# A change to a kernel

A Trainium2 kernel in raw Bass for eight cores. Each change is traced through the code before it is run; then its result is given, and at the end why.

## The inputs

From the reference program:

~~~python
D_MODEL = 1024
BATCH = 1
SEQ = 512
DEPTH = 1
HEAD_DIM = 64
ATTN_SCALE = HEAD_DIM ** -0.5
NSA_HEADS = 8
NSA_KV = 2
NSA_REP = NSA_HEADS // NSA_KV
NSA_WIDTH = NSA_HEADS * HEAD_DIM
CMP_LEN = 32
CMP_STRIDE = 16
CMP_HIDDEN = 256
SEL_LEN = 64
SEL_TOPN = 8
NSA_WINDOW = 512
SWA_HEADS = 8
SWA_KV = 2
SWA_REP = SWA_HEADS // SWA_KV
SWA_WIDTH = SWA_HEADS * HEAD_DIM
SWA_WINDOW = 128
Q_BLOCK = 128
D_FF = 2816
FFN_RES = 0.5
RMS_EPS = 1e-6
NEG_INF = -1e30
SEL_BONUS = 1e4
IN_SIZES = (NSA_WIDTH, 2 * NSA_KV * HEAD_DIM, 2 * NSA_KV * HEAD_DIM, 2 * NSA_KV * HEAD_DIM,
            3 * NSA_HEADS, SWA_WIDTH, 2 * SWA_KV * HEAD_DIM, 2 * D_MODEL)
IN_WIDTH = NSA_WIDTH + 6 * NSA_KV * HEAD_DIM + 3 * NSA_HEADS + SWA_WIDTH + 2 * SWA_KV * HEAD_DIM + 2 * D_MODEL
kernel_name = "hybrid_nsa_swa_sink_macaron_adaln"
_drawn_inputs = setup_inputs
def setup_inputs(seed: int = 0) -> dict:
    key = jax.random.key(seed)
    ks = jax.random.split(key, 25)
    L, D = DEPTH, D_MODEL
    def nrm(k, shape, scale):
        return jax.random.normal(k, shape, jnp.float32) * scale
    return {
        "x": nrm(ks[0], (BATCH, SEQ, D), 1.0),
        "c": nrm(ks[1], (BATCH, D), 1.0),
        "w_ada": nrm(ks[2], (L, D, 9 * D), D ** -0.5),
        "b_ada": nrm(ks[3], (L, 9 * D), 0.01),
        "g_ffn1": 1.0 + nrm(ks[4], (L, D), 0.02),
        "w1_gate": nrm(ks[5], (L, D, D_FF), D ** -0.5),
        "w1_up": nrm(ks[6], (L, D, D_FF), D ** -0.5),
        "w1_down": nrm(ks[7], (L, D_FF, D), D_FF ** -0.5),
        "g_mix": 1.0 + nrm(ks[8], (L, D), 0.02),
        "w_in": nrm(ks[9], (L, D, IN_WIDTH), D ** -0.5),
        "cmp_pos_k": nrm(ks[10], (L, CMP_LEN, HEAD_DIM), 0.1),
        "cmp_w1_k": nrm(ks[11], (L, CMP_LEN, HEAD_DIM, CMP_HIDDEN), (CMP_LEN * HEAD_DIM) ** -0.5),
        "cmp_w2_k": nrm(ks[12], (L, CMP_HIDDEN, HEAD_DIM), CMP_HIDDEN ** -0.5),
        "cmp_pos_v": nrm(ks[13], (L, CMP_LEN, HEAD_DIM), 0.1),
        "cmp_w1_v": nrm(ks[14], (L, CMP_LEN, HEAD_DIM, CMP_HIDDEN), (CMP_LEN * HEAD_DIM) ** -0.5),
        "cmp_w2_v": nrm(ks[15], (L, CMP_HIDDEN, HEAD_DIM), CMP_HIDDEN ** -0.5),
        "sinks": nrm(ks[16], (L, SWA_KV, SWA_REP), 1.0),
        "w_up_a": nrm(ks[17], (L, NSA_WIDTH, D), NSA_WIDTH ** -0.5),
        "w_up_b": nrm(ks[18], (L, SWA_WIDTH, D), SWA_WIDTH ** -0.5),
        "w_out": nrm(ks[19], (L, D, D), D ** -0.5),
        "g_ffn2": 1.0 + nrm(ks[20], (L, D), 0.02),
        "w2_gate": nrm(ks[21], (L, D, D_FF), D ** -0.5),
        "w2_up": nrm(ks[22], (L, D, D_FF), D ** -0.5),
        "w2_down": nrm(ks[23], (L, D_FF, D), D_FF ** -0.5),
        "g_final": 1.0 + nrm(ks[24], (D,), 0.02),
    }
def setup_inputs(seed=0):
    import zlib
    import numpy as np
    out = dict(_drawn_inputs(seed))
    spreads = {}
    factors = {'b_ada': 4.536,
     'g_ffn1': 6.8,
     'g_mix': 7.871,
     'cmp_pos_k': 8.0,
     'cmp_pos_v': 33.032,
     'g_ffn2': 7.691,
     'g_final': 8.091,
     'sinks': 8.0}
    for name, (base, spread) in spreads.items():
        noise = np.random.default_rng([zlib.crc32(name.encode()), seed]).standard_normal(out[name].shape)
        drawn = base * np.exp(spread * noise) if base else spread * noise
        out[name] = __import__('jax').numpy.asarray(drawn.astype(out[name].dtype))
    for name, factor in factors.items():
        out[name] = (out[name] * factor).astype(out[name].dtype)
    return out
~~~

## The kernel

This version passes the check below. Parts that the changes do not touch are left out, as marked.

~~~python
import math
from contextlib import ExitStack
import numpy as np
import concourse.bass as bass
from concourse import mybir
F32 = mybir.dt.float32
F32R = mybir.dt.float32r
I32 = mybir.dt.int32
ALU = mybir.AluOpType
ACT = mybir.ActivationFunctionType
AX = mybir.AxisListType
CORES = 8
P = 128
D = 1024
DT = D // P
T = 512
QT = T // P
OWN = T // CORES
OWN0 = T - OWN
FF = 2816
FT = FF // P
GROUPS = FT // 2
DH = 64
HEADS = 8
KV = 2
REP = HEADS // KV
PAIRS = HEADS // 2
CMP_LEN, CMP_STRIDE = 32, 16
NCB = T // CMP_STRIDE
HID_C = 256
# ... lines 31 to 37 left out
X_TILES = 2
HT = T // 2
V_G, V_SLOPE, V_SINK, V_FLAG = 72, 104, 108, 112
V_END = 113
B_ALL, B_SWA, B_CMP = 0, T, T + 2 * P
# ... lines 43 to 49 left out
FIRST = 4
FIRST_W = FIRST * 2 * P
SLICES = 5
# ... lines 53 to 56 left out
K_TILES = ["kc", "vc", "ks", "kw", "kb"]
KTS = len(K_TILES)
CH = 512
# ... lines 60 to 62 left out
SLOTS = 14
def block_names(name, words):
    return [f"{name}_{i}" for i in range(words // SLOT)]
CW1 = {c: block_names(f"cw1_{c}", CMP_LEN // 2 * HID_C) for c in "kv"}
Q = block_names("q", DT * 2 * CH)
GM = [block_names(f"gate_{c}", DT * D) for c in "ab"]
UP = [block_names(f"up_{c}", REP * D) for c in "ab"]
OUT = block_names("out", DT * D)
GU = [block_names(f"gu{c}", DT * 2 * chunk_width(c)) for c in range(CHUNKS)]
DN = [block_names(f"dn{c}", chunk_width(c) // P * D) for c in range(CHUNKS)]
STREAM = Q + GM[0] + [n for both in zip(CW1["k"], CW1["v"]) for n in both] + GM[1] + UP[0] + UP[1] + OUT + GU[0]
# ... lines 74 to 101 stand in the diff
    n = [0]
    def step(by=1):
        n[0] += by
        return n[0]
    return step
def split_terms(hi_a, lo_a, hi_b, lo_b):
    return ((hi_a, hi_b), (lo_a, hi_b), (hi_a, lo_b))
def allocate(nc, ctx):
# ... lines 110 to 112 left out
    def at(name, shape, dt, kb):
        return nc.alloc_sbuf_tensor_at(name, shape, dt, offset=base + int(kb * 1024))
# ... lines 115 to 119 left out
    k.at, k.sem = at, sem
    k.bank = [ctx.enter_context(nc.psum_tensor(f"bank{i}", [P, 512], F32)) for i in range(8)]
# ... lines 122 to 136 left out
    k.fac = at("factor", [P, 4, PAIRS], F32, 49.875)
# ... lines 138 to 140 left out
    k.idF = at("identF", [P, P], F32, 50.5)
    k.cw2 = at("cmp_w2", [P, 2, 2, DH], F32, 51)
# ... lines 143 to 153 left out
    k.hidh = at("f1_hid_hi", [P, 4, T], F32R, 106)
    k.hidl = at("f1_hid_lo", [P, 4, T], F32R, 114)
    k.sil = at("f1_sil", [P, 2, T], F32, 122)
    k.hid = at("f1_hid", [P, 2, T], F32, 126)
    k.ada = at("ada_ring", [P, ADA_RING, D], F32, 130)
    k.cbc = at("c_broadcast", [P, D], F32, 146)
# ... lines 160 to 170 stand in the diff
    k.sq1 = at("sq1", [P, 4, T], F32, 90)
    k.sum1 = at("sq1_sum", [P, T], F32, 98)
    k.y1 = [at(f"y1_{j}", [P, T], F32, kb) for j, kb in enumerate((106, 108, 110))]
# ... lines 174 to 180 stand in the diff
    k.blk = at("cmp_blocks", [P, 2, CMP_LEN // 2, KV, NCB], F32, 142)
    k.ge = at("gelu", [P, 4, HID_C], F32, 122)
# ... lines 183 to 195 stand in the diff
    k.rows = at("rows_before_transpose", [P, HALF], F32, 11)
    k.mgT = at("merged_T", [P, QT, 2, OWN], F32, 13)
    k.sil2 = at("f2_sil", [OWN, 2, CH], F32, 122)
    k.hid2 = at("f2_hid", [OWN, 2, CH], F32, 126)
    k.hidT2 = at("f2_hid_T", [P, 2, CH // P, OWN], F32, 130)
    k.sq = at("own_squares", [P, DT, OWN], F32, 132)
    k.xn = at("own_xn", [P, DT, OWN], F32, 134)
    k.out = at("own_out", [P, DT, OWN], F32, 136)
    k.hg = at("own_h_gained", [P, DT, OWN], F32, 138)
    k.slot = [at(f"stream_slot{j}", [P, SLOT], F32, kb)
              for j, kb in enumerate(PLACE_KB)]
    return k
def norm_buffers(k, sq, total, y, ss, bc):
    s, at = Record(), k.at
    s.sq = at("sq2", [P, 4, HT], F32, sq)
    s.sum = at("sq_sum2", [P, HT], F32, total)
    s.y = [at(f"y2_{j}", [P, HT], F32, kb) for j, kb in enumerate(y)]
    s.s_sq, s.s_sum, s.s_sqmm, s.s_chain = (k.sem(f"n2_{x}") for x in ("sq", "sum", "sqmm", "chain"))
    s.s_rstd, s.s_bc, s.s_y = (k.sem(f"n2_{x}") for x in ("rstd", "bc", "y"))
    s.s_uh, s.s_ul = (k.sem(f"n2_{x}") for x in ("uh", "ul"))
    s.ss, s.bc = [k.bank[i] for i in ss], [k.bank[i] for i in bc]
    return s
OWN_HALF, PAST_HALF = 0, 1
def tokens_of(half):
    return slice(HT, T) if half == OWN_HALF else slice(0, HT)
def norm_scalar_square(k, s, act, t, half):
# ... lines 222 to 225 left out
    k.nc.scalar.activation(s.sq[:, t % 4], k.hT[:, t, tokens_of(half)], ACT.Square).then_inc(s.s_sq, 1)
# ... lines 227 to 246 left out
        mm = k.nc.tensor.matmul(s.bc[half][:, q * P:(q + 1) * P], k.rstd[:, column:column + 1].to_broadcast([P, P]),
                                k.idF[:, :], start=True, stop=True)
# ... lines 249 to 267 left out
def norm_power(k, pool, mean, rstd, ready, n, done):
    pool.wait_ge(ready, n)
    parts, cols = rstd.shape
    k.nc.gpsimd.tensor_tensor(rstd, mean, k.minus_half[0:parts, 0:cols], ALU.pow).then_inc(done, 1)
def split_hi(k, act, hi, raw, done):
    k.nc.scalar.activation(hi, raw, ACT.Copy).then_inc(done, 1)
def split_lo(builder, lo, raw, hi, done):
    builder.tensor_tensor(lo, raw, hi.bitcast(F32), ALU.subtract).then_inc(done, 1)
def build(nc, a):
    with ExitStack() as ctx:
        k = allocate(nc, ctx)
        S = k.sem
        bank = k.bank
        n2 = k.norm2
        s_vec, s_c, s_consts, s_idf, s_ones = S("vec_in"), S("c_in"), S("consts_in"), S("identity_in"), S("ones_set")
# ... lines 283 to 290 left out
        s_slice_in = [S(f"first_or_early_slot_in{j}") for j in range(SLICES)]
        s_slice_hi, s_slice_lo, s_step = S("first_hi"), S("first_lo"), S("first_step")
        bank_ss1, bank_bc1 = bank[7], bank[6]
        s_mod1, s_mod = S("mod1_ready"), S("mod_ready")
        pair = lambda name: [S(f"f1_{name}{s}") for s in range(2)]
        s_raw_gu, s_gu_hi, s_gu_lo = pair("gu_in"), pair("gu_hi"), pair("gu_lo")
        s_gate, s_up, s_sil = pair("gate"), pair("up"), pair("silu")
        s_hid, s_hid_hi, s_hid_lo = pair("hid"), pair("hid_hi"), pair("hid_lo")
# ... lines 299 to 306 stand in the diff
            return before + sum(signal_of(place) == first for place in PLACE[:i + 1])
        s_used = S("slot_used")
        s_k, s_k_out, s_v, s_v_out = S("k_projected"), S("k_copied"), S("v_projected"), S("v_copied")
        s_uo, s_ho = S("u_own"), S("h_own")
        s_blk = S("cmp_blocks")
        s_q_out, s_qT, s_qT_out = S("q_copied"), S("q_turned"), S("qT_copied")
        s_gn, s_gn_out = S("nsa_gates_projected"), S("nsa_gates")
        s_gx, s_th, s_ge, s_geT, s_geT_out = (S(x) for x in ("gelu_x", "gelu_tanh", "gelu", "gelu_turned",
                                                             "geluT_copied"))
        s_c2, s_c2_out = S("cmp_out"), S("cmp_copied")
        BR = ("kw", "ks", "kb", "kc")
        s_sc, s_add, s_max = S("scores"), S("scores_biased"), S("scores_maximum")
        s_exp, s_fac, s_p = S("exp"), S("factor"), S("weighted")
        upto = lambda b, p=PAIRS: PAIRS * BR.index(b) + p
# ... lines 321 to 339 left out
        def wait_product(eng, name):
            eng.wait_ge(s_used, item[name] + 1)
        def wait_weights(pe, name):
            i = item[name]
            pe.wait_ge(s_slot[PLACE[i]], 16 * loads_until(i))
        GLAST = GROUPS - 1
        EARLY_KEYS = 6
# ... lines 347 to 353 stand in the diff
        K_DONE = {"kb": 1, "kc": 2, "vc": 3, "ks": 4, "kw": 5}
        ada_of_group = [[], [], list(range(ADA_GATE, ADA_GATE + ADA_PER_GROUP))]
# ... lines 356 to 361 stand in the diff
        def gu_parts(g, s):
            return [x[:, s] for x in k.gu]
        def dn_parts(g):
# ... lines 365 to 376 left out
        def copy_pT(copy, b, p):
            g, pr = p // 2, p % 2
            n, rows = key_tiles(b), NCB if b == "kc" else P
            src = bank[5 + turned[b, p] % 2][0:rows, 0:n * P].rearrange("k (t c) -> k t c", t=n)
            cols = slice(pr * P, (pr + 1) * P)
# ... lines 382 to 389 left out
        with nc.Block() as block:
            @block.sync
            def _(sp):
# ... lines 393 to 405 left out
                def load_dn(g):
                    if g == GLAST:
                        sp.wait_ge(s_up[0], GROUPS)
                        sp.wait_ge(s_dn_hi, 2 * g)
                    elif g == 0:
                        sp.wait_ge(s_ss1, 1)
                    elif g == 1:
                        sp.wait_ge(s_up[1], 2)
                    elif g == 2:
                        sp.wait_ge(s_dn_mm, DT)
                    else:
                        sp.wait_ge(s_dn_mm, DT * g)
# ... lines 418 to 420 left out
                def load_stream(i):
                    j = PLACE[i]
                    if FREED_BY[i]:
                        sp.wait_ge(s_used, FREED_BY[i])
                    elif j == ADA_A:
                        sp.wait_ge(s_ada_used, len(ADA_ORDER))
                    elif j == 0:
                        sp.wait_ge(s_up[0], GROUPS)
                    elif j == U_A:
                        if i < P_FIRST:
                            sp.wait_ge(s_up[1], GROUPS)
                        else:
                            sp.wait_ge(s_y, 1)
                    elif j == P_A:
                        sp.wait_ge(s_pT, turned["kw", PAIRS - 1])
                    elif j == P_B:
                        sp.wait_ge(s_pT, turned["ks", PAIRS - 1])
                    elif j == 2:
# ... lines 439 to 448 stand in the diff
                    tiles = slice(part * X_TILES, (part + 1) * X_TILES)
                    sp.dma_start(k.hT[:, tiles], a.xT[part]).then_inc(s_x[part], 16)
                for kt in range(DT):
                    load_ada(2 * kt)
                    load_ada(2 * kt + 1)
                    if kt == 0:
                        sp.dma_start(k.vec[:, :], a.vec).then_inc(s_vec, 16)
# ... lines 456 to 462 left out
                for g in range(2, GROUPS):
# ... lines 464 to 471 left out
                    if g == 2:
                        for dst, src in ((k.cw2[:, :, :, :], a.cw2), (k.cpos[:, :, :], a.cpos),
                                         (k.wgn[:, :, :], a.wgn), (k.tab[:, :], a.tab)):
                            sp.dma_start(dst, src).then_inc(s_consts, 16)
                    if g < GLAST:
                        load_gu(g + 1, 1)
# ... lines 478 to 484 stand in the diff
                        load_stream(0)
                    load_dn(g)
                for i in range(1, len(STREAM)):
                    load_stream(i)
                sp.wait_ge(s_h3, 3)
                sp.dma_start(a.out.rearrange("(t p) n -> p t n", p=P), k.out[:, :, :]).then_inc(s_store, 16)
                sp.wait_ge(s_store, 16)
            @block.gpsimd
            def _(pool):
                G = nc.gpsimd
                G.memset(k.ones_row[:, :], 1.0).then_inc(s_ones, 1)
                G.memset(k.ones[:, :], 1.0).then_inc(s_ones, 1)
                G.memset(k.minus_half[:, :], -0.5).then_inc(s_ones, 1)
                pool.wait_ge(s_ones, 3)
                norm_power(k, pool, k.mean[:, :], k.rstd[:, :], s_chain1, 1, s_rstd1)
                def power2(half):
                    cols = slice(half * HT // P, (half + 1) * HT // P)
                    norm_power(k, pool, k.mean[:, cols], k.rstd[:, cols], n2.s_chain, half + 1, n2.s_rstd)
                power2(OWN_HALF)
# ... lines 504 to 522 stand in the diff
                norm_power(k, pool, k.mean[0:OWN, 0:1], k.rstd[0:OWN, 0:1], n3.s_chain, 1, n3.s_rstd)
                pool.wait_ge(s_h3, 2)
                G.tensor_tensor(k.hg[:, :, :], k.ho[:, :, :], wide(k.vec[:, V_G + 3 * DT:V_G + 4 * DT]), ALU.mult)\
                    .then_inc(n4.s_u, 1)
                norm_power(k, pool, k.mean[0:OWN, 0:1], k.rstd[0:OWN, 0:1], n4.s_chain, 1, n4.s_rstd)
            @block.scalar
            def _(act):
                A = nc.scalar
                act.dma_start(k.idF[:, :], a.ident).then_inc(s_idf, 16)
# ... lines 532 to 540 left out
                def slice_hi(kt):
                    act.wait_ge(s_slice_in[kt % SLICES], (kt // SLICES + 1) * 16)
                    split_hi(k, act, k.first[1][:, kt % SLICES], k.first[0][:, kt % SLICES], s_slice_hi)
                def gu_hi(g, s):
                    act.wait_ge(s_raw_gu[s], (g - 1) * 16)
                    raw, hi, _ = gu_parts(g, s)
                    split_hi(k, act, hi, raw, s_gu_hi[s])
                def dn_hi(g):
                    raw, hi, _ = dn_parts(g)
                    if g == GLAST:
                        act.wait_ge(s_up[1], GROUPS)
# ... lines 552 to 589 left out
                for g in range(3, GROUPS):
# ... lines 591 to 594 left out
                    if g < GLAST:
                        gu_hi(g + 1, 0)
                    hid_hi(g, 1)
# ... lines 598 to 607 stand in the diff
                    norm_scalar_square(k, n2, act, t, half)
                for t in range(DT):
                    square2(OWN_HALF, t)
                for t in range(DT):
                    norm_high(k, n2, act, t, OWN_HALF)
# ... lines 613 to 616 left out
                act.wait_ge(s_dn_mm, DT * GROUPS + DT)
# ... lines 618 to 622 left out
                def keys_out(name):
                    act.wait_ge(s_k, K_DONE[name])
                    width = T if name != "kb" else HT
                    A.activation(k.kT[name][:, :], bank[K_BANK[K_TILES.index(name)]][:, 0:width], ACT.Copy).then_inc(s_k_out, 1)
                def values_out(tt):
                    act.wait_ge(s_v, V_ORDER.index(tt) + 1)
                    n = 2 if tt < 2 else 3
                    A.activation(k.v[:, tt, 0:n].rearrange("p b c -> p (b c)"), bank[V_BANK[tt]][:, 0:n * P],
                                 ACT.Copy).then_inc(s_v_out, 1)
                def merge_gate_out(x):
                    wait_product(act, GM[x][-1])
                    A.activation(k.gm[x][:, :], bank[GM_BANK[x]][:, :], ACT.Sigmoid).then_inc(s_gm_out, 1)
# ... lines 635 to 638 left out
                act.wait_ge(s_qT, 1)
                A.activation(k.qT[:, :, :, :].rearrange("p s m i -> p m s i"),
                             bank[3][:, :].rearrange("p (m s i) -> p m s i", m=REP, s=2), ACT.Copy).then_inc(s_qT_out, 1)
                keys_out("kw")
# ... lines 643 to 648 stand in the diff
                def exps(b, places=range(PAIRS)):
                    for n in places:
                        p = pair_order(b)[n]
                        act.wait_ge(s_max, upto(b, n + 1))
                        if b == "kb" and n == 0:
                            act.wait_ge(s_nmin, 1)
                        x = BR.index(b)
                        A.activation(k.s[b][:, p], k.s[b][:, p], ACT.Exp, bias=k.nmax[:, x, p:p + 1],
                                     accum_out=k.den[:, x, p:p + 1]).then_inc(s_exp, 1)
                    if b == "kb":
                        act.wait_ge(s_den, 1)
                        A.activation(k.sink_exp[:, :], k.sink_exp[:, :], ACT.Exp).then_inc(s_sexp, 1)
                def pT_out(b, pairs=range(PAIRS)):
                    for p in pairs:
                        act.wait_ge(s_pT, turned[b, p])
                        copy_pT(A.copy, b, p).then_inc(s_pT_out, 1)
# ... lines 665 to 685 stand in the diff
                for x in range(2):
                    act.wait_ge(s_y, x + 1)
                    A.activation(k.y[:, x].rearrange("p m i -> p (m i)"), bank[x][:, 0:2 * P], ACT.Copy)\
# ... lines 689 to 693 left out
                def rows_out(name, done):
                    wait_product(act, name)
                    for cols in row_halves:
                        A.activation(k.rows[:, cols], bank[6][:, cols], ACT.Copy).then_inc(done, 1)
                rows_out(OUT[-1], s_o_out)
                def own_squares(o, h_done):
                    for h in range(2):
                        act.wait_ge(h_done, h + 1)
                        tiles = slice(h * QT, (h + 1) * QT)
                        A.activation(k.sq[:, tiles], k.ho[:, tiles], ACT.Square).then_inc(o.s_sq, 1)
                own_squares(n3, s_h2)
                A.activation(k.warm[:, :], k.ones[:, :], ACT.Silu)
                for c in range(CHUNKS):
# ... lines 707 to 710 left out
                    A.activation(k.sil2[:, c % 2, 0:w], bank[2 + c % 2][0:OWN, 0:w], ACT.Silu).then_inc(s_sil2, 1)
# ... lines 712 to 718 left out
            def _(dve):
# ... lines 720 to 744 left out
                def slice_lo(kt):
                    dve.wait_ge(s_slice_hi, kt + 1)
                    raw, hi, lo = (x[:, kt % SLICES] for x in k.first)
                    split_lo(V, lo, raw, hi, s_slice_lo)
                def gu_lo(g, s):
                    dve.wait_ge(s_gu_hi[s], g - 1)
                    raw, hi, lo = gu_parts(g, s)
                    split_lo(V, lo, raw, hi, s_gu_lo[s])
                def dn_lo(g):
                    raw, hi, lo = dn_parts(g)
# ... lines 755 to 829 left out
                for g in range(3, GROUPS):
# ... lines 831 to 845 left out
                        add_down(g - 1, m)
                    if g < GLAST:
                        gu_lo(g + 1, 1)
# ... lines 849 to 855 stand in the diff
                        dve.wait_ge(s_mod, 3)
                        for x in (1, 2):
                            V.scalar_tensor_tensor(k.gain[:, x], k.mod[:, (3 * x + 1) * DT:(3 * x + 2) * DT], 1.0,
                                                   k.vec[:, V_G + x * DT:V_G + (x + 1) * DT], ALU.add, ALU.mult)
                        V.tensor_copy(k.gate[:, 1], k.mod[:, 5 * DT:6 * DT])
                        V.tensor_scalar(k.gate[:, 2], k.mod[:, 8 * DT:], 0.5, None, ALU.mult).then_inc(s_mod, 1)
                def add_last(half, m):
                    u, cols = half * DT + m, tokens_of(half)
                    dve.wait_ge(s_dn_mm, GLAST * DT + u + 1)
                    V.scalar_tensor_tensor(k.hT[:, m, cols], bank[LAST_BANKS[u % len(LAST_BANKS)]][:, 0:HT],
                                           k.gate[:, 0, m:m + 1], k.hT[:, m, cols], ALU.mult, ALU.add).then_inc(s_bank, 1)
                def mean2(half):
                    dve.wait_ge(n2.s_sqmm, half + 1)
# ... lines 869 to 881 left out
                dve.wait_ge(n2.s_bc, 1)
# ... lines 883 to 907 left out
                for c in range(2):
                    dve.wait_ge(s_k, K_DONE[K_TILES[c]])
                    for g in range(KV):
                        for par in range(2):
                            half = slice(par * DH, (par + 1) * DH)
                            dst, pos = k.blk[half, c, :, g], k.cpos[half, c]
                            rows = bank[c][g * DH:(g + 1) * DH, :]
# ... lines 915 to 943 left out
                def biased(b, places=range(PAIRS)):
                    i = BR.index(b)
                    lo, w = {"kw": (B_ALL, T), "ks": (B_ALL, T), "kb": (B_SWA, 2 * P), "kc": (B_CMP, NCB)}[b]
# ... lines 947 to 1039 left out
            def _(pe):
                M = nc.tensor.matmul
                def gate_up(g, s, kts, parts=(0, 1)):
                    _, hi, lo = gu_parts(g, s)
# ... lines 1044 to 1051 left out
                def down(g):
                    _, hi, lo = dn_parts(g)
# ... lines 1054 to 1068 left out
                def down_last(half, m):
                    _, hi, lo = k.dn_last
                    u, cols, w = half * DT + m, tokens_of(half), slice(m * P, (m + 1) * P)
# ... lines 1072 to 1118 left out
                def first_product(kt, f, part, j):
                    _, hi, lo = (x[:, kt % SLICES] for x in k.first)
# ... lines 1121 to 1123 left out
                tiles = [(f, part) for f in range(FIRST) for part in range(2)]
# ... lines 1125 to 1159 left out
                for m in range(DT):
                    if m == 2:
                        norm_tensor_sums(k, n2, pe, 0)
                    if m == 6:
# ... lines 1164 to 1186 stand in the diff
                    rows = slice(tt % 2 * P, (tt % 2 + 1) * P)
                    for kt in range(DT):
                        for j, (x, v) in enumerate(split_terms(k.u2h[half][:, kt, rows], k.u2l[half][:, kt, rows],
                                                               k.vhi[:, kt, 0:w], k.vlo[:, kt, 0:w])):
                            mm = M(bank[V_BANK[tt]][:, 0:w], x, v, start=(kt == 0 and j == 0),
                                   stop=(kt == DT - 1 and j == 2))
                    mm.then_inc(s_v, 1)
                def both_halves(out, x, w, n, first, last):
                    for h in range(2):
                        mm = M(out[h * OWN:(h + 1) * OWN, 0:n], x, w[:, h * n:(h + 1) * n], start=first, stop=last,
                               skip_group_check=True)
                    return mm
                def project(out, names, xs, n=CH, hook=None, hook_block=None):
                    per = SLOT // (2 * n)
                    for b, name in enumerate(names):
                        if hook and b == (hook_block or len(names) // 2):
                            hook()
                        wait_weights(pe, name)
                        here = xs[b * per:(b + 1) * per]
                        for j, x in enumerate(here):
                            i = b * per + j
                            mm = both_halves(out, x, weights(name)[:, j * 2 * n:(j + 1) * 2 * n], n, i == 0,
                                             i == len(xs) - 1)
                        mm.then_inc(s_used, 1)
                u_own = [k.uo[:, kt] for kt in range(DT)]
# ... lines 1212 to 1225 stand in the diff
                pe.wait_ge(s_q_out, 1)
# ... lines 1227 to 1239 stand in the diff
                mm.then_inc(s_gn, 1)
                def compress():
                    per = SLOT // HID_C
                    pe.wait_ge(s_k_out, 2)
# ... lines 1244 to 1252 left out
                def scores(b):
                    if b == "kw":
                        pe.wait_ge(s_qT_out, 1)
                        pe.wait_ge(s_v_out, 2)
                        pe.wait_ge(s_blk, 2)
                    elif b == "ks":
                        pe.wait_ge(s_add, upto("kw"))
                    elif b == "kb":
                        pe.wait_ge(s_add, upto("ks"))
                    else:
                        pe.wait_ge(s_c2_out, 1)
                    for pr in range(2):
                        for g in range(KV):
                            rows = slice(g * DH, (g + 1) * DH)
                            q = k.qT[rows, 1 if b == "kb" else 0, pr * 2:pr * 2 + 2].rearrange("p r i -> p (r i)")
                            keys_ = (k.kcT if b == "kc" else k.kT[b])[rows, :]
                            mm = M(scores_bank(b, g * 2 + pr), q, keys_, start=(pr == 0 or b in ("kw", "ks")), stop=True,
                                   skip_group_check=True)
                        if b in ("kw", "ks") or pr == 1:
                            mm.then_inc(s_sc, 2 if b in ("kw", "ks") else PAIRS)
                def turn(b):
                    n, rows = key_tiles(b), NCB if b == "kc" else P
                    for p in range(PAIRS):
                        i = turned[b, p]
                        pe.wait_ge(s_p, upto(b, p + 1))
                        if i == 2:
                            pe.wait_ge(s_gx, 1)
# ... lines 1280 to 1287 stand in the diff
                    n = key_tiles(b)
                    for t in range(n):
                        for g in range(KV):
                            cols = slice(g * DH, (g + 1) * DH)
                            if b == "kc":
                                v, p = k.vc[:, g], k.pT[b][:, g]
                            else:
                                v = k.v[:, t + QT - n, {"ks": 0, "kw": 1, "kb": 2}[b], cols]
                                p = k.pT[b][:, g, t]
                            mm = M(out[cols, 0:2 * P], v, p, start=(first and t == 0), stop=(last and t == n - 1),
                                   skip_group_check=True)
                    return mm
# ... lines 1300 to 1333 stand in the diff
                pe.wait_ge(s_add, upto("kc"))
                for x in range(2):
                    pe.wait_ge(s_y_out, x + 1)
                    project(bank[2 + x], UP[x], [k.y[:, x, m] for m in range(REP)])
# ... lines 1338 to 1345 left out
                project(bank[6], OUT, [k.mgT[:, t % QT, t // QT] for t in range(DT)],
                        hook=lambda: pe.wait_ge(s_mgT_out, 2), hook_block=1)
# ... lines 1348 to 1417 left out
def kernel(**inputs):
# ... lines 1419 to 1421 left out
    cols = lambda v: v.reshape(-1, P).T
    w_in = x["w_in"][0]
    at = {"qn": 0, "kc": 512, "vc": 640, "ks": 768, "vs": 896, "kw": 1024, "vw": 1152, "gn": 1280, "qs": 1304,
          "kb": 1816, "vb": 1944, "ga": 2072, "gb": 2072 + D}
    tiles = lambda w: w.reshape(-1, P, w.shape[-1])
# ... lines 1427 to 1450 left out
    shared = dict(
# ... lines 1452 to 1456 left out
        wk=np.stack([tiles(part(n, P)).transpose(1, 0, 2) for n in K_TILES], axis=1),
        wv=tiles(np.concatenate([part(n, P) for n in ("vs", "vw", "vb")], axis=1)).transpose(1, 0, 2),
        wgn=tiles(part("gn", 3 * HEADS)[:, gate_order]).transpose(1, 0, 2),
        cw2=np.stack([x[n][0].reshape(2, P, DH).transpose(1, 0, 2) for n in ("cmp_w2_k", "cmp_w2_v")], axis=1),
# ... lines 1461 to 1467 left out
    for core in range(CORES):
        table, flag = _tables(core)
        rolled = np.roll(x["x"][0], -OWN * (core + 1), axis=0)
        cores.append(dict(shared, xT=np.ascontiguousarray(rolled.T.reshape(DT // X_TILES, X_TILES, P, T).transpose(0, 2, 1, 3)),
                          tab=table, vec=np.ascontiguousarray(np.concatenate(vec + [flag, unused], axis=1))))
# ... lines 1473 to 1483 left out
~~~

## The check

Each version is built for the chip and then run in the instruction-level simulator with its race detector on. The run must end, and the outputs must be finite and agree with the reference within bounds. A version can fail by a data race, a semaphore race, a deadlock, NaN or inf, wrong values, a read of memory that it has not written, or a refusal by the build. The simulator fills memory that was never written with NaN and refuses most reads of bytes that still belong to an earlier tile. The race detector takes semaphore waits and drains, with what follows from them, as order. Queue order serves between TensorE's matmuls and transposes, except in the row-tile case below; on another engine it does not order a compute instruction's write after an earlier compute instruction's read, whatever the distance. It also counts as data races, when nothing orders them, two engines on one PSUM bank and 32-partition quadrant, reads included; two matmuls from different row tiles of one tiling mode into one bank and quadrant; and two Pool instructions in which different Q7 cores both read or both write the same 16 partitions, the cores being counted from each operand's start partition. A wait on an engine's compute instruction covers its earlier compute instructions. Most reads of SBUF or PSUM bytes last written under another tensor's name are refused, padding included.

## Change 1, to the kernel above

~~~diff
--- before.py
+++ after.py
@@ -74,28 +74,31 @@
 for _c in range(1, CHUNKS):
     STREAM += GU[_c] + DN[_c - 1]
 STREAM += DN[-1]
-PLACE_KB = (74, 82, 90, 98, 58, 66, 106, 114, 150, 182, 158, 190, 166, 174, 130, 138, 32, 40, 16, 24)
+PLACE_KB = (74, 82, 90, 98, 58, 66, 106, 114, 150, 158, 186, 166, 194, 174, 130, 138, 32, 40, 16, 24, 122)
 PLACES = len(PLACE_KB)
-ADA_A, ADA_B, U_A, U_B, P_A, P_B = 14, 15, 16, 17, 18, 19
-PLACE = [ADA_A, 0, U_A, U_B, ADA_B, 1, 2, 3, 4, 5]
-FREED_BY = [0] * 10
-for _place in (ADA_A, 0, 1, 2, 3):
-    FREED_BY.append(PLACE.index(_place) + 1)
-    PLACE.append(_place)
-PLACE += [8, 9, 10, 11]
-FREED_BY += [0] * 4
-for _slot in (8, 9, 11):
-    FREED_BY.append(_slot + 1)
-    PLACE.append(PLACE[_slot])
-PLACE += [12, 13, 6, 7]
-FREED_BY += [0] * 4
+ADA_A, ADA_B, U_A, U_B, P_A, P_B, F_X = 14, 15, 16, 17, 18, 19, 20
+K_SLIDING, K_A, K_B, K_C, K_D, V_A = 8, 9, 10, 11, 12, 13
+PLACE = [ADA_A, 0, U_A, U_B, ADA_B, 1, 2, 3, F_X, 4, 5]
+FREED_BY = [0] * len(PLACE)
+def reuse(*slots):
+    for slot in slots:
+        FREED_BY.append(slot + 1)
+        PLACE.append(PLACE[slot])
+def fresh(*places):
+    for place in places:
+        FREED_BY.append(0)
+        PLACE.append(place)
+reuse(0, 1)
+fresh(K_SLIDING)
+reuse(5, 6, 7)
+fresh(K_A, K_B, K_C, K_D, V_A, 6, 7)
+reuse(9, 10)
 P_FIRST = len(PLACE)
-PLACE += [P_A, PLACE[12], PLACE[13], P_B, PLACE[14], PLACE[15], U_A, U_B]
-FREED_BY += [0, 13, 14, 0, 15, 16, 0, 0]
-while len(PLACE) < len(STREAM):
-    _slot = len(PLACE) - SLOTS - 4
-    FREED_BY.append(_slot + 1)
-    PLACE.append(PLACE[_slot])
+fresh(P_A)
+reuse(12, 13, 14, 15)
+fresh(P_B, U_A, U_B)
+for _slot in range(16, 16 + len(STREAM) - len(PLACE)):
+    reuse(_slot)
 class Record:
     pass
 def counter():
@@ -160,11 +163,12 @@
     k.ada_extra = [at(f"ada_extra{j}", [P, D], F32, kb) for j, kb in enumerate((190, 194, 198, 202))]
     k.c_row = at("c_row", [1, D], F32, 112)
     k.ones_row = at("ones_row", [1, P], F32, 116)
-    k.kraw = at("k_w_raw", [P, KTS, DT, P], F32, 150)
-    k.klo = at("k_w_lo", [P, KTS, DT, P], F32R, 150)
-    k.khi = at("k_w_hi", [P, KTS, DT, P], F32R, 182)
-    k.vraw = at("v_w_raw", [P, DT, 3 * P], F32, 170)
-    k.vlo = at("v_w_lo", [P, DT, 3 * P], F32R, 170)
+    four = [P, KTS - 1, DT, P]
+    k.kraw, k.klo, k.khi = (at("k_w_raw", four, F32, 158), at("k_w_lo", four, F32R, 158), at("k_w_hi", four, F32R, 186))
+    one = [P, DT, P]
+    k.kbraw, k.kblo, k.kbhi = (at("kb_w_raw", one, F32, 150), at("kb_w_lo", one, F32R, 150), at("kb_w_hi", one, F32R, 154))
+    k.vraw = at("v_w_raw", [P, DT, 3 * P], F32, 174)
+    k.vlo = at("v_w_lo", [P, DT, 3 * P], F32R, 174)
     k.vhi = at("v_w_hi", [P, DT, 3 * P], F32R, 106)
     k.uo = at("u_own", [P, DT, OWN], F32, 202)
     k.ho = at("h_own", [P, DT, OWN], F32, 204)
@@ -174,7 +178,7 @@
     k.rms1 = at("rms1_broadcast", [P, T], F32, 100)
     k.u2h = [at(f"u2_hi_{name}", [P, DT, HT], F32R, kb) for name, kb in (("own", 16), ("past", 32))]
     k.u2l = [at(f"u2_lo_{name}", [P, DT, HT], F32R, kb) for name, kb in (("own", 24), ("past", 40))]
-    k.norm2 = norm_buffers(k, sq=146, total=122, y=(124, 125, 126), ss=(2, 7), bc=(3, 2))
+    k.norm2 = norm_buffers(k, sq=146, total=118, y=(119, 120, 121), ss=(2, 7), bc=(3, 2))
     k.kT = {"ks": at("kT_selected", [P, T], F32, 0), "kw": at("kT_window", [P, T], F32, 2),
             "kb": at("kT_sliding", [P, 2 * P], F32, 4)}
     k.v = at("values", [P, QT, 3, P], F32, 5)
@@ -183,13 +187,12 @@
     k.geT = at("gelu_T", [P, 2, P], F32, 126)
     k.kcT = at("kc_T", [P, NCB], F32, 127)
     k.vc = at("vc", [NCB, KV, DH], F32, 127.25)
-    k.qT = at("q_T", [P, 2, REP, OWN], F32, 128)
+    k.qT = at("q_T", [P, 2, REP, OWN], F32, 13)
     k.s = {"kw": at("p_window", [P, PAIRS, T], F32, 16), "ks": at("p_selected", [P, PAIRS, T], F32, 24),
            "kb": at("p_sliding", [P, PAIRS, 2 * P], F32, 130), "kc": at("p_cmp", [P, PAIRS, NCB], F32, 138)}
     k.pT = {"kw": at("pT_window", [P, KV, QT, 2 * P], F32, 32), "ks": at("pT_selected", [P, KV, QT, 2 * P], F32, 40),
             "kb": at("pT_sliding", [P, KV, 2, 2 * P], F32, 134), "kc": at("pT_cmp", [NCB, KV, 2 * P], F32, 138.5)}
-    k.q = at("q_rows", [P, CH], F32, 119)
-    k.diag = {b: at(f"diagonal_{b}", [P, PAIRS, P], F32, kb) for b, kb in (("kw", 142), ("ks", 146), ("kb", 148), ("kc", 122))}
+    k.q = at("q_rows", [P, CH], F32, 13)
     k.y = at("y_T", [P, 2, REP, OWN], F32, 200)
     k.gm = [at(f"merge_gates_{n}", [P, HALF], F32, kb) for n, kb in (("a", 11), ("b", 144))]
     k.mg = at("merge_parts", [P, 2, HALF], F32, 146)
@@ -299,8 +302,8 @@
         s_raw_dn, s_raw_dn1 = pair("dn_in"), pair("dn_early_in")
         s_dn_hi, s_dn_lo, s_dn_mm, s_bank = S("f1_dn_hi"), S("f1_dn_lo"), S("f1_down"), S("f1_down_bank_free")
         s_kv_in, s_k_hi, s_k_lo, s_v_hi, s_v_lo = S("kv_w_in"), S("k_w_hi"), S("k_w_lo"), S("v_w_hi"), S("v_w_lo")
-        s_slot = [S(f"slot_in{j}") for j in range(SLOTS)] + s_slice_in + s_slice_in[1:2]
-        signal_of = lambda place: ADA_B if place == P_B else place
+        s_slot = [S(f"slot_in{j}") for j in range(SLOTS)] + s_slice_in + s_slice_in[1:2] + s_slice_in[4:5]
+        signal_of = lambda place: {P_B: ADA_B, F_X: P_A}.get(place, place)
         def loads_until(i):
             first = signal_of(PLACE[i])
             before = len(range(first - SLOTS, DT, SLICES)) if first >= SLOTS else 0
@@ -347,7 +350,7 @@
         row_halves = [slice(h * HALF // 2, (h + 1) * HALF // 2) for h in range(2)]
         LAST_BANKS = (4, 5, 6, 7, 0, 1)
         V_BANK = (6, 4, 7, 2)
-        GM_BANK = (7, 7)
+        GM_BANK = (7, 4)
         V_ORDER = (2, 3, 0, 1)
         K_BANK = (0, 1, 4, 5, 6)
         KB = K_TILES.index("kb")
@@ -356,6 +359,8 @@
         ada_of_group += [list(range(i, i + ADA_PER_GROUP))
                          for i in range(ADA_GATE + ADA_PER_GROUP, len(ADA_ORDER), ADA_PER_GROUP)]
         ada_of_group += [[] for _ in range(GROUPS - len(ada_of_group))]
+        def k_parts(i):
+            return tuple(x[:, :, :] for x in (k.kbraw, k.kbhi, k.kblo)) if i == KB else (k.kraw[:, i], k.khi[:, i], k.klo[:, i])
         def ada_weights(i):
             j = i % ADA_BUFS
             return k.ada[:, j] if j < ADA_RING else k.ada_extra[j - ADA_RING][:, :]
@@ -439,10 +444,17 @@
                         sp.wait_ge(s_dn_mm, DT * GLAST)
                     elif j == 4:
                         sp.wait_ge(s_dn_mm, DT * GROUPS + DT)
-                    elif j == 8:
+                    elif j == K_SLIDING:
+                        sp.wait_ge(s_k, K_DONE["kb"])
+                    elif j == K_A:
+                        sp.wait_ge(s_k, K_DONE["vc"])
+                    elif j == K_C:
                         sp.wait_ge(s_k, KTS)
-                    elif j == 12:
+                    elif j == V_A:
                         sp.wait_ge(s_v, QT)
+                    elif j == F_X:
+                        for s in range(2):
+                            sp.wait_ge(s_hid_lo[s], GROUPS)
                     sp.dma_start(k.slot[j][:, :], a.stream[i]).then_inc(s_slot[j], 16)
                 sp.dma_start(k.c_row[:, :], a.c).then_inc(s_c, 16)
                 for part in range(DT // X_TILES):
@@ -478,7 +490,8 @@
                     if g == 3:
                         sp.dma_start(k.kraw[:, 0:2], a.wk[:, 0:2]).then_inc(s_kv_in, 16)
                     elif g == 4:
-                        sp.dma_start(k.kraw[:, 2:], a.wk[:, 2:]).then_inc(s_kv_in, 16)
+                        sp.dma_start(k.kraw[:, 2:], a.wk[:, 2:KB]).then_inc(s_kv_in, 16)
+                        sp.dma_start(k.kbraw[:, :, :], a.wk[:, KB]).then_inc(s_kv_in, 16)
                     elif g == 5:
                         sp.dma_start(k.vraw[:, :, :], a.wv).then_inc(s_kv_in, 16)
                     if g == GLAST:
@@ -504,19 +517,20 @@
                 pool.wait_ge(s_bank, DT * GROUPS)
                 G.tensor_copy(k.ho[:, :, :], k.hT[:, :, OWN0:T]).then_inc(s_ho, 1)
                 power2(PAST_HALF)
-                def diagonals(b):
+                def weigh(b):
                     i = BR.index(b)
                     pool.wait_ge(s_fac, i + 1)
-                    for p in range(0, PAIRS, 2):
-                        G.tensor_tensor(k.diag[b][:, p:p + 2], k.idF[:, :].unsqueeze(1).to_broadcast([P, 2, P]),
-                                        k.fac[:, i, p:p + 2].unsqueeze(2).to_broadcast([P, 2, P]), ALU.mult).then_inc(s_p, 2)
-                pool.wait_ge(s_idf, 16)
-                wait_product(pool, CW1["v"][-1])
-                diagonals("kw")
-                diagonals("ks")
-                diagonals("kb")
-                pool.wait_ge(s_geT, 1)
-                diagonals("kc")
+                    width = {"kw": T, "ks": T, "kb": 2 * P, "kc": NCB}[b]
+                    if b == "kc":
+                        G.tensor_tensor(k.s[b][:, :, :], k.s[b][:, :, :],
+                                        k.fac[:, i].unsqueeze(2).to_broadcast([P, PAIRS, width]), ALU.mult)\
+                            .then_inc(s_p, PAIRS)
+                        return
+                    for p in range(PAIRS):
+                        G.tensor_tensor(k.s[b][:, p], k.s[b][:, p], k.fac[:, i, p:p + 1].to_broadcast([P, width]),
+                                        ALU.mult).then_inc(s_p, 1)
+                for b in BR:
+                    weigh(b)
                 wide = lambda x: x.unsqueeze(2).to_broadcast([P, DT, OWN])
                 pool.wait_ge(s_h2, 2)
                 G.tensor_tensor(k.hg[:, :, :], k.ho[:, :, :], wide(k.gain[:, 2]), ALU.mult).then_inc(n3.s_u, 1)
@@ -598,10 +612,11 @@
                     if g < GLAST:
                         gu_hi(g + 1, 1)
                     if g == GLAST - 1:
-                        act.wait_ge(s_kv_in, 48)
+                        act.wait_ge(s_kv_in, 64)
                         act.wait_ge(s_ada_used, len(ADA_ORDER))
                         for i in range(KTS):
-                            split_hi(k, act, k.khi[:, i], k.kraw[:, i], s_k_hi)
+                            raw, hi, _ = k_parts(i)
+                            split_hi(k, act, hi, raw, s_k_hi)
                 dn_hi(GLAST)
                 def square2(half, t):
                     act.wait_ge(s_bank, DT * (GLAST + half) + t + 1)
@@ -643,6 +658,8 @@
                 keys_out("ks")
                 values_out(2)
                 values_out(3)
+                values_out(0)
+                values_out(1)
                 act.wait_ge(s_gn, 1)
                 A.activation(k.gn[:, :, :], bank[6][:, 0:3 * PAIRS].rearrange("p (b x) -> p b x", b=3),
                              ACT.Sigmoid).then_inc(s_gn_out, 1)
@@ -665,21 +682,20 @@
                 exps("kw")
                 act.wait_ge(s_gx, 4)
                 A.activation(k.ge[:, 2], k.ge[:, 1], ACT.Tanh, scale=math.sqrt(2 / math.pi)).then_inc(s_th, 1)
-                exps("ks", (0, 1))
+                pT_out("kw", (0, 1))
+                exps("ks", (0,))
+                pT_out("kw", (2, 3))
                 act.wait_ge(s_geT, 1)
                 A.activation(k.geT[:, :, :].rearrange("p h n -> p (h n)"), bank[7][:, 0:2 * P], ACT.Copy)\
                     .then_inc(s_geT_out, 1)
-                values_out(0)
-                exps("ks", (2, 3))
-                values_out(1)
+                exps("ks", (1, 2, 3))
                 act.wait_ge(s_c2, 1)
                 A.activation(k.kcT[:, :], bank[7][:, 2 * P:2 * P + NCB], ACT.Copy)
                 A.activation(k.vc[:, :, :].rearrange("n g d -> n (g d)"), bank[7][0:NCB, 3 * P:4 * P], ACT.Copy)\
                     .then_inc(s_c2_out, 1)
-                pT_out("kw")
                 exps("kb")
+                exps("kc")
                 pT_out("ks")
-                exps("kc")
                 pT_out("kb")
                 pT_out("kc")
                 merge_gate_out(1)
@@ -849,7 +865,8 @@
                     if g == GLAST - 1:
                         for i in range(KTS):
                             dve.wait_ge(s_k_hi, i + 1)
-                            split_lo(V, k.klo[:, i], k.kraw[:, i], k.khi[:, i], s_k_lo)
+                            raw, hi, lo = k_parts(i)
+                            split_lo(V, lo, raw, hi, s_k_lo)
                         dve.wait_ge(s_ada_used, len(ADA_ORDER))
                         V.tensor_tensor(k.mod[:, 3 * DT:], k.mod_raw[:, 3 * DT:], k.vec[:, 3 * DT:9 * DT], ALU.add)\
                             .then_inc(s_mod, 1)
@@ -1164,23 +1181,28 @@
                         norm_tensor_broadcast(k, n2, pe, 0)
                     down_last(1, m)
                 def keys(i, kt, half, terms):
-                    products = split_terms(k.khi[:, i, kt], k.klo[:, i, kt], k.u2h[half][:, kt], k.u2l[half][:, kt])
+                    _, hi, lo = k_parts(i)
+                    products = split_terms(hi[:, kt], lo[:, kt], k.u2h[half][:, kt], k.u2l[half][:, kt])
                     cols = slice(0, HT) if i == KB else tokens_of(half)
                     for j in terms:
                         w, x = products[j]
                         mm = M(bank[K_BANK[i]][:, cols], w, x, start=(kt == 0 and j == 0), stop=(kt == DT - 1 and j == 2))
                     if kt == DT - 1 and j == 2 and half == (OWN_HALF if i == KB else PAST_HALF):
                         mm.then_inc(s_k, 1)
-                def keys_of(half, kt):
-                    tiles = [i for i in range(KTS) if half == OWN_HALF or i != KB]
-                    pe.wait_ge(n2.s_uh, half * DT + kt + 1)
-                    for i in tiles:
-                        if half == OWN_HALF and kt == 0 and i == KB:
+                def own_keys(kt):
+                    pe.wait_ge(n2.s_uh, OWN_HALF * DT + kt + 1)
+                    for i in range(KTS):
+                        if kt == 0 and i == KB:
                             pe.wait_ge(s_bank, DT * GROUPS + DT - 1)
-                        keys(i, kt, half, (0, 1))
-                    pe.wait_ge(n2.s_ul, half * DT + kt + 1)
-                    for i in tiles:
-                        keys(i, kt, half, (2,))
+                        keys(i, kt, OWN_HALF, (0, 1))
+                    pe.wait_ge(n2.s_ul, OWN_HALF * DT + kt + 1)
+                    for i in range(KTS):
+                        keys(i, kt, OWN_HALF, (2,))
+                def past_keys(i):
+                    for kt in range(DT):
+                        pe.wait_ge(n2.s_uh, PAST_HALF * DT + kt + 1)
+                        pe.wait_ge(n2.s_ul, PAST_HALF * DT + kt + 1)
+                        keys(i, kt, PAST_HALF, (0, 1, 2))
                 def token_values(tt):
                     w = 2 * P if tt < 2 else 3 * P
                     half = OWN_HALF if tt >= 2 else PAST_HALF
@@ -1212,14 +1234,14 @@
                 pe.wait_ge(s_k_lo, KTS)
                 pe.wait_ge(s_bank, DT * GROUPS + DT - 2)
                 for kt in range(EARLY_KEYS):
-                    keys_of(OWN_HALF, kt)
+                    own_keys(kt)
                 def past_sums():
                     pe.wait_ge(s_bank, DT * GROUPS + DT)
                     norm_tensor_sums(k, n2, pe, PAST_HALF)
                 pe.wait_ge(s_uo, DT)
                 project(bank[3], Q, u_own, hook=past_sums)
                 for kt in range(EARLY_KEYS, DT):
-                    keys_of(OWN_HALF, kt)
+                    own_keys(kt)
                     if kt == DT - 2:
                         norm_tensor_broadcast(k, n2, pe, PAST_HALF)
                 project(bank[GM_BANK[0]], GM[0], u_own)
@@ -1227,13 +1249,17 @@
                 for m in range(REP):
                     mm = nc.tensor.transpose(bank[3][:, m * P:(m + 1) * P], k.q[:, m * P:(m + 1) * P], k.idF[:, :])
                 mm.then_inc(s_qT, 1)
-                for kt in range(DT):
-                    keys_of(PAST_HALF, kt)
+                for i in range(KTS):
+                    if i != KB:
+                        past_keys(i)
                 pe.wait_ge(s_v_lo, 1)
                 pe.wait_ge(s_gm_out, 1)
                 token_values(2)
                 token_values(3)
-                pe.wait_ge(s_k_out, 1)
+                pe.wait_ge(s_k_out, 3)
+                token_values(0)
+                token_values(1)
+                pe.wait_ge(s_v_out, 3)
                 pe.wait_ge(s_consts, 64)
                 for kt in range(DT):
                     mm = both_halves(bank[6], k.uo[:, kt], k.wgn[:, kt], 3 * PAIRS, kt == 0, kt == DT - 1)
@@ -1280,8 +1306,8 @@
                         if i >= 3:
                             pe.wait_ge(s_pT_out, i - 2)
                         for t in range(n):
-                            mm = M(bank[5 + i % 2][0:rows, t * P:(t + 1) * P], k.s[b][:, p, t * rows:(t + 1) * rows],
-                                   k.diag[b][:, p], start=True, stop=True)
+                            mm = nc.tensor.transpose(bank[5 + i % 2][0:rows, t * P:(t + 1) * P],
+                                                     k.s[b][:, p, t * rows:(t + 1) * rows], k.idF[:, :])
                         mm.then_inc(s_pT, 1)
                 def values(b, out, first, last):
                     pe.wait_ge(s_pT_out, turned[b, PAIRS - 1])
@@ -1300,34 +1326,32 @@
                 scores("kw")
                 compress()
                 scores("ks")
-                pe.wait_ge(s_gn_out, 1)
-                token_values(0)
+                turn("kw")
                 pe.wait_ge(s_ge, 2)
                 for h in range(2):
                     mm = nc.tensor.transpose(bank[7][:, h * P:(h + 1) * P], k.ge[:, 0, h * P:(h + 1) * P], k.idF[:, :])
                 mm.then_inc(s_geT, 1)
-                pe.wait_ge(s_k_out, 3)
-                token_values(1)
-                pe.wait_ge(s_geT_out, 1)
-                for g in range(KV):
-                    for h in range(2):
-                        M(bank[7][g * DH:(g + 1) * DH, 2 * P:2 * P + NCB], k.cw2[:, 0, h],
-                          k.geT[:, h, g * NCB:(g + 1) * NCB], start=(h == 0), stop=(h == 1), skip_group_check=True)
-                for g in range(KV):
-                    for h in range(2):
-                        cols = slice(DH + g * NCB, DH + (g + 1) * NCB)
-                        mm = M(bank[7][0:NCB, 3 * P + g * DH:3 * P + (g + 1) * DH], k.geT[:, h, cols], k.cw2[:, 1, h],
-                               start=(h == 0), stop=(h == 1), skip_group_check=True)
-                mm.then_inc(s_c2, 1)
-                scores("kb")
-                scores("kc")
+                def between_merge_gates():
+                    pe.wait_ge(s_geT_out, 1)
+                    for g in range(KV):
+                        for h in range(2):
+                            M(bank[7][g * DH:(g + 1) * DH, 2 * P:2 * P + NCB], k.cw2[:, 0, h],
+                              k.geT[:, h, g * NCB:(g + 1) * NCB], start=(h == 0), stop=(h == 1), skip_group_check=True)
+                    for g in range(KV):
+                        for h in range(2):
+                            cols = slice(DH + g * NCB, DH + (g + 1) * NCB)
+                            mm = M(bank[7][0:NCB, 3 * P + g * DH:3 * P + (g + 1) * DH], k.geT[:, h, cols], k.cw2[:, 1, h],
+                                   start=(h == 0), stop=(h == 1), skip_group_check=True)
+                    mm.then_inc(s_c2, 1)
+                    scores("kb")
+                    scores("kc")
                 pe.wait_ge(s_v_out, QT)
-                turn("kw")
-                project(bank[GM_BANK[1]], GM[1], u_own, hook=lambda: turn("ks"))
+                project(bank[GM_BANK[1]], GM[1], u_own, hook=between_merge_gates)
+                pe.wait_ge(s_add, upto("kb"))
+                values("kw", bank[0], True, False)
+                turn("ks")
                 turn("kb")
                 turn("kc")
-                pe.wait_ge(s_add, upto("kb"))
-                values("kw", bank[0], True, False)
                 values("ks", bank[0], False, False)
                 values("kc", bank[0], False, True).then_inc(s_y, 1)
                 values("kb", bank[1], True, True).then_inc(s_y, 1)
~~~

### Trace

1. The diff in order:
   - `PLACE_KB`, `PLACE`, `FREED_BY`: places 8 to 13 move to 150, 158, 186, 166, 194, 174; place 20 (`F_X`) appears at 122.
   - K weights: four tiles raw/lo at 158 and hi at 186; the `kb` tile at 150/154; V raw/lo at 174.
   - Norm buffers go to 118 to 121, `qT` and `q` to 13; `diag` goes.
   - `s_slot` gains an alias for `F_X`; `GM_BANK` becomes (7, 4).
   - `k_parts` is added, `load_stream` gets new waits, `s_kv_in` gets a fourth DMA.
   - Pool: `weigh` scales `k.s` in place. ACT: splits, `values_out`, `exps` and `pT_out` reorder. DVE: `split_lo` goes through `k_parts`.
   - PE: `own_keys`, `past_keys`, earlier `token_values`, transposes in `turn`, a new hook.

2. Block size. Places sit 8 KiB apart (74, 82, 90, 98). `project` has `per = SLOT // (2 * n)`, and the constant is left out. The old list uses 150, 158, 166, 174, 182, 190 as neighbours, and with 2048 words Q has 8192/2048 = 4 blocks, which suits the first places. Stream indices are then Q 0-3, GM[0] 4-7, CW1 8-11, GM[1] 12-15, UP 16-19, OUT 20-23, GU[0] from 24.

3. `PLACE` by hand. First eleven: 14, 0, 16, 17, 15, 1, 2, 3, 20, 4, 5. `reuse(0, 1)`: index 11 at place 14 (freed 1), 12 at 0 (freed 2). `fresh(K_SLIDING)`: 13 at 8. `reuse(5, 6, 7)`: 14, 15, 16 at 1, 2, 3. The next `fresh`: 17 to 23 at 9, 10, 11, 12, 13, 6, 7. `reuse(9, 10)`: 24, 25 at 4, 5. Then 26 at 18; 27 to 30 at 0, 8, 1, 2; 31, 32, 33 at 19, 16, 17. The last loop starts with slot 16 at index 34 (place 3) and always follows the latest occupant. The table agrees with itself.

4. Can `F_X` and `P_A` confuse their shared semaphore? `signal_of(20)` is 18, `before` is `len(range(4, 8, 5))` = 1, so index 8 waits for 32 and index 26 for 48. The load of 26 sits behind `s_pT` for the kw turns, which PE issues after `compress` has waited on index 8. No early increment can fill the count.

5. Does `F_X` at 122-130 meet sil and hid? The load waits for `s_hid_lo[s] >= GROUPS` on both s, after which hid has been read. The norm buffers left 122 for 118-122, the upper half of `f1_hid_lo` (114-122), whose four tiles suggest two groups; group 10 would then use 114-118. `vhi` is 106-118. No conflict shows here; the tile indices are left out.

6. K weights against reuse. A tile is 8*128*4 = 4 KiB. kc and vc: lo 158-166, hi 186-194; places 9 and 10 load after `s_k >= 3`, and the PE order kb, kc, vc, ks, kw agrees with `K_DONE`. ks and kw: lo 166-174, hi 194-202; places 11 and 12 load after `s_k >= 5`. Place 8 waits for kb's 1. Place 13 (174-182) waits for `s_v >= 4`. The weights are finished with in each case.

7. Who else owns 194-202 later? Place 12 is `stream_slot12` at 194, 8 KiB, so 194-202. The unchanged line is `k.y = at("y_T", [P, 2, REP, OWN], F32, 200)`: 2*4*64*4 = 2048 bytes, 200-202. The highest old place was 190, ending at 198, so this overlap of 2 KiB is new.

8. When is each written? Index 20 (OUT_0) is loaded to place 12 with `FREED_BY` 0. No branch names `j == 12` now, so it follows index 19's wait for `s_k >= KTS` and is issued soon after. `y` is written by ACT: `act.wait_ge(s_y, x + 1)` and an `A.activation(k.y[:, x]...)`. Does something order DMA 20 before that write? Its completion goes to `s_slot[12]` alone. PE first waits on that in `project(bank[6], OUT, ...)`, after both UP projections. The Trainium skill's DMA page says that only the full completion count means the data has landed and that DMAs on one queue do not order each other. A wait on `s_slot[11]`, raised by the earlier block 19, therefore does not cover block 20. PE before `s_y` touches GM[1] (indices 12-15) and nothing in place 12.

9. Could the order run the other way, with y's readers before the load? The load's waits are `s_k` and `s_used` values of at most 8; y needs all turns. SP never waits for `s_y` before index 32. The two writes to 200-202 are unordered. On the usual timing the load lands first, y overwrites the last quarter of OUT_0, and the OUT matmul later reads those bytes from `stream_slot12`, last written as `y_T`.

10. Remaining places. `q` and `qT` share 13-15: `qT` is copied after `s_qT`, which follows the reads of `q`. `mgT` is there later. The q copier is left out. `weigh` multiplies SBUF tensors on Pool, all 128 partitions, legal, with `s_p` of 1 per pair or 4 for kc, giving `upto` 4, 8, 12, 16. The transposes read `k.s` after `s_p`.

11. Banks. GM[1] goes to bank 4, whose `token_values(1)` copy is covered by `s_v_out >= QT`. Inside GM[1] the hook writes bank 7 after `s_geT_out`. The kb and kc score banks are left out. `s_kv_in >= 64` matches four DMAs of 16. `values_out` on ACT follows V order 2, 3, 0, 1.

12. Weighing. The place table, shared semaphore and K reuse close. Place 12 over `y_T` does not: two writes with no order on any schedule, met at ACT's y copy, ahead of the read of OUT_0. The later read under another name is a second symptom. The forecast is a data race on SBUF 200-202.

Verdict before the run: it fails with a data race (chance of passing: 4 in 100).

### Result

The version failed with a data race.

~~~text
RaceCondition: Single-core race (core 0)
WRITE(y_T_145) without proper synchronization with prior op WRITE(stream_slot12_170) that updates slot_in12 to 16, but this WRITE only waited on slot_in12 >= 0. The prior op is SDMA packets on HWDGE queue of SP (qSPDynamicHW) engines 0,1,2,3,4,5,6,7,8,9,10,11,12,13,14,15 (#154 on engine 0).
Prior Instruction I-446 :  SP DMACopy out=[dt.float32@stream_slot12_170_set:[[2048, 128], [1, 2048]]] in=[dt.float32@in_stream_set+5242880:[[2048, 128], [1, 2048]]] queue=qSPDynamicHW mode=Copy oob_is_err=True cce_op=AluOpType.bypass single_packet=False ant_dge_precooked=True  update:S[slot_in12]+=16
Current Instruction I-990 : ACT Activation wait:S[y_ready]>=1 out=[dt.float32@y_T_145_set:[[512, 128], [1, 256]]] in=[dt.float32@bank0_set:[[512, 128], [1, 256]], 0, 1, 0] func=ActivationFunctionType.Copy  update:S[y_copied]++1
~~~

## Trying a fix

Steps 7 to 9 found it: `stream_slot12` now covers 194 to 202 KiB and `y_T` still starts at 200. I-446 raises `slot_in12` to 16, while I-990 waits only for `y_ready` and so counts 0 of it. `y_T` needs space of its own; 182 to 186 lies between places 13 and 10, its V weights read before `s_y`.

~~~diff
--- before.py
+++ after.py
@@ -194,5 +194,5 @@
             "kb": at("pT_sliding", [P, KV, 2, 2 * P], F32, 134), "kc": at("pT_cmp", [NCB, KV, 2 * P], F32, 138.5)}
     k.q = at("q_rows", [P, CH], F32, 13)
-    k.y = at("y_T", [P, 2, REP, OWN], F32, 200)
+    k.y = at("y_T", [P, 2, REP, OWN], F32, 182)
     k.gm = [at(f"merge_gates_{n}", [P, HALF], F32, kb) for n, kb in (("a", 11), ("b", 144))]
     k.mg = at("merge_parts", [P, 2, HALF], F32, 146)
~~~

The 2 KiB of `y_T` then fill 182 to 184, clear of place 13, which ends at 182, and of place 10, which starts at 186. All `token_values` reads of `v_w_lo` precede `s_y` on PE, and ACT waits for `s_y`. No wait or count changes. The risk is a left-out tile there, unlikely because the old place 9 used these bytes, or a second fault in left-out bank or tile lines that the first one hid. Chance of passing: 86 in 100.

The patched version passed the check.

The run confirms that `y_T` at 182 to 184 KiB removes the race; it was not run on a chip. The patch cures the fault by separating the bytes and gives up no overlap and no part of the change. That no left-out tile is still in use on those bytes when `y_T` is written was a guess, which the check did not contradict. Holding `OUT_0` until `s_used` reaches 20, after both `UP` products, would by the code also serve (not run), at the price of its early load and of the early loads queued behind it on SP.

## Why change 1 failed

The check's race rule decides the case: two writes to the same bytes need an order between them, here a wait that covers the first. By the Trainium skill's DMA page, a load has landed only at its full completion count. Before the change no wait between a stream load and `y_T` was needed, since the highest stream place ended at 198 KiB.

A chip would be harmed too (not run). With the load landed first, `y_T` replaces the last quarter of `OUT_0`, which the `OUT` product then reads. With the load landing late, `y_T` can be overwritten.

The trace in hindsight. The trace's forecast was right, by the right cause, and steps 7 to 9 decided it. Recounted, these hold: index 20 at place 12, highest `FREED_BY` up to there 8, `y_T` 2048 bytes.

Step 1 is wrong that places 8 to 13 all move: places 8 and 13 keep 150 and 174, and only 9 to 12 move. Step 9 leaves out other waits that SP passes before index 20, such as those on `s_hid_lo` and `s_dn_mm`; none of them comes after `y_T` is used. Step 5 guessed how the `f1_hid_lo` tiles rotate. Steps 4, 10 and 11 leaned on left-out lines of `compress`, the `q` copier and the score banks. The patched version leaves all of these unchanged and passed, so the check found nothing there.

To carry over. When streamed slots are moved to new addresses, recompute each slot's byte range and compare it with every later buffer that kept its address. For each overlap, find the order that puts one buffer's writes and reads before the other's first write, whichever comes first; a part of a load's completion count does not show it written.
